# A change to a kernel

A Trainium2 kernel in Tile. Each change is traced through the code before it is run; then its result is given, and at the end why.

## The inputs

From the reference program:

~~~python
D_MODEL = 1024
BATCH = 1
SEQ = 1024
DEPTH = 1
CHUNK = 64
MEM_TOKENS = 256
SSM_WIDTH = D_MODEL // 2
SSM_GROUP_CH = 16
SSM_GROUPS = SSM_WIDTH // SSM_GROUP_CH
SSM_STATE = 64
FOX_WIDTH = D_MODEL - SSM_WIDTH
FOX_HEAD_DIM = 64
FOX_HEADS = FOX_WIDTH // FOX_HEAD_DIM
Q_BLOCK = 128
IN_PROJ_COLS = SSM_WIDTH + 3 * FOX_WIDTH + FOX_HEADS
XA_HEADS = 4
XA_HEAD_DIM = D_MODEL // XA_HEADS
FFN_HIDDEN = int(math.ceil(8 * D_MODEL / 3 / 256) * 256)
RMS_EPS = 1e-6
NEG_INF = -1e30
DT_MIN = 1e-3
DT_MAX = 1e-1
kernel_name = "hybrid_s5_fox_memxattn_block"
~~~

The reference program's inputs, by name, type and shape:

~~~text
x: float32 [1, 1024, 1024]
mem: float32 [1, 256, 1024]
mix_pre_g: float32 [1024]
w_in: float32 [1024, 2056]
ssm_a_re: float32 [32, 64]
ssm_a_im: float32 [32, 64]
ssm_log_dt: float32 [32]
ssm_b_re: float32 [32, 64, 16]
ssm_b_im: float32 [32, 64, 16]
ssm_c_re: float32 [32, 16, 64]
ssm_c_im: float32 [32, 16, 64]
ssm_d: float32 [512]
ssm_glu_w: float32 [512, 512]
ssm_glu_b: float32 [512]
fox_f_bias: float32 [8]
ssm_out_g: float32 [512]
fox_out_g: float32 [512]
w_out: float32 [1024, 1024]
mix_post_g: float32 [1024]
xa_pre_g: float32 [1024]
mem_g: float32 [1024]
xa_wq: float32 [1024, 1024]
xa_wkv: float32 [1024, 2048]
xa_wo: float32 [1024, 1024]
xa_post_g: float32 [1024]
ffn_pre_g: float32 [1024]
w_gate: float32 [1024, 2816]
w_up: float32 [1024, 2816]
w_down: float32 [2816, 1024]
ffn_post_g: float32 [1024]
~~~

## The kernel

This version passes the check below. Parts that the changes do not touch are left out, as marked.

~~~python
from contextlib import ExitStack
import concourse.bass as bass
import concourse.tile as tile
from concourse import mybir
from concourse.masks import make_identity
from concourse._compat import with_exitstack
F32 = mybir.dt.float32
F32R = mybir.dt.float32r
BF16 = mybir.dt.bfloat16
AF = mybir.ActivationFunctionType
ALU = mybir.AluOpType
PSUM = bass.MemoryType.PSUM
DRAM = bass.MemoryType.DRAM
P = 128
S = 1024
D = 1024
KT = D // P
NT = S // P
EPS = 1e-6
NEG = -1e30
NH = 8
NG = 32
NP = NG // 2
L = 8
NC = S // L
XH = 4
NF = 22
TWO_PI = 6.283185307179586
C1 = 6.28125
C2 = TWO_PI - C1
MAGIC = 12582912.0
RATE = 1.02
HP = 16 * (L - 1)
V1_AT = (2, 1, 1, 1, 1)
HID = ("11", "12", "22", "S1", "S2", "S3", "S4")
EVB = 13
OPB = 10
WARM = 11
def bc(ap, axis, n):
    ap = ap.unsqueeze(axis)
    shape = list(ap.shape)
    shape[axis] = n
    return ap.broadcast_to(shape)
@with_exitstack
def layer(ctx: ExitStack, tc: tile.TileContext, a, out):
    nc = tc.nc
    dve, act, pool, pe, sp = nc.vector, nc.scalar, nc.gpsimd, nc.tensor, nc.sync
    const = ctx.enter_context(tc.tile_pool(name="const", bufs=1))
    small = ctx.enter_context(tc.tile_pool(name="small", bufs=3))
    slabp = ctx.enter_context(tc.tile_pool(name="slabp", bufs=16))
    front = ctx.enter_context(ExitStack())
    t4 = front.enter_context(tc.tile_pool(name="t4", bufs=1))
    rawp = front.enter_context(tc.tile_pool(name="rawp", bufs=2))
    whlp = front.enter_context(tc.tile_pool(name="whlp", bufs=3))
    psg = ctx.enter_context(tc.tile_pool(name="psg", bufs=4, space=PSUM))
    two = ctx.enter_context(ExitStack())
    pss = two.enter_context(tc.tile_pool(name="pss", bufs=2, space=PSUM))
    dram = ctx.enter_context(tc.tile_pool(name="dram", bufs=1, space=DRAM))
    def slab(shape, dt=F32R):
        return slabp.tile(shape, dt, name="slab", tag="slab")
    def whl(shape, dt=F32R):
        return whlp.tile(shape, dt, name="whl", tag="whl")
    def raw(shape):
        return rawp.tile(shape, F32, name="raw", tag="raw")
    def g_ps(shape):
        return psg.tile(shape, F32, name="g", tag="g")
    def s_ps(shape):
        return pss.tile(shape, F32, name="s", tag="s")
    def sm(n, name):
        return small.tile([P, n], F32, name=name, tag=name)
    ident = const.tile([P, P], F32, name="ident")
    make_identity(nc, ident)
    identb = const.tile([P, P], BF16, name="identb")
    dve.tensor_copy(identb, ident)
    ones = const.tile([P, 1], F32, name="ones")
    dve.memset(ones, 1.0)
    epsc = const.tile([P, 2], F32, name="epsc")
    for i in range(2):
        dve.memset(epsc[:, i:i + 1], (EPS, 4 * EPS)[i])
    maskb = const.tile([P, P], BF16, name="maskb")
    pool.memset(maskb, 0.0)
    pool.affine_select(out=maskb, in_=maskb, pattern=[[-1, P]], compare_op=ALU.is_ge,
                       fill=-NEG, base=0, channel_multiplier=1)
    gains = const.tile([P, 6, KT], F32, name="gains")
    with tc.high_priority(offset=2 * 5000):
        sp.dma_start(out=gains, in_=a["gains"])
    g_mix, g_xa, g_mem, g_out, g_pre_ffn = (gains[:, i, :] for i in range(5))
    glub = const.tile([P, 4], F32, name="glub")
    sp.dma_start(out=glub, in_=a["glu_b"])
    dve.tensor_scalar(out=glub, in0=glub, scalar1=0.5, scalar2=None, op0=ALU.mult)
    r_s = const.tile([P, NT], F32, name="r_s")
    r_f = const.tile([P, NT], F32, name="r_f")
    fb = const.tile([8, 1], F32, name="fb")
    sp.dma_start(out=fb, in_=a["f_bias"])
    def split(hi, lo, src, mul=None, lo_eng=None):
        first = act.activation(out=hi, in_=src, func=AF.Copy, scale=1.0 if mul is None else mul)
        if mul is None:
            (lo_eng or dve).tensor_tensor(out=lo, in0=src, in1=hi.bitcast(F32), op=ALU.subtract)
        else:
            dve.scalar_tensor_tensor(out=lo, in0=src, scalar=mul, in1=hi.bitcast(F32),
                                     op0=ALU.mult, op1=ALU.subtract)
        return first
    def mm3(ps, lh, ll, rh, rl, first, last):
        pe.matmul(ps, lh, rh, start=first, stop=False)
        pe.matmul(ps, lh, rl, start=False, stop=False)
        pe.matmul(ps, ll, rh, start=False, stop=last)
    def rsqrt_mean(r, ss, n, eps=EPS, ahead=None):
# ... lines 108 to 127 left out
    fetched = []
    stA, stB, stC = pool, pool, pool
    def tables(name):
        tc.keep_in_program_order(act.preload_act_table_set(name))
    def load_w(src, shape, first=0, stage=None):
        w = tt(stage, [P, D]) if stage else raw([P, D])
        hl = whl([P, 2, D])
        if not first:
            fetched.append(sp.dma_start(out=w, in_=src))
        for cs in (slice(0, first), slice(first, D)):
            if cs.start < cs.stop:
                if first:
                    sp.dma_start(out=w[:, cs], in_=src[:, cs])
                with tc.high_priority(offset=boost):
                    split(hl[:, 0, cs], hl[:, 1, cs], w[:, cs])
        v = hl.rearrange("p t (a b) -> p t a b", b=shape)
        return v[:, 0], v[:, 1]
    def row_bcast(r, n, wide=False):
        rb = tt("yt", [P, n * P]) if n == 2 else tt("d", [P, n * P])
        halves = [s_ps([P, n * P])] if wide else [g_ps([P, min(4, n) * P]) for _ in range(0, n, 4)]
        for j in range(n):
            ps = halves[0][:, j * P:(j + 1) * P] if wide else halves[j // 4][:, (j % 4) * P:(j % 4 + 1) * P]
            pe.transpose(ps, r[:, j:j + 1].broadcast_to([P, P]), ident)
        for j in range(0, n, 4):
            cs = slice(j * P, min(j + 4, n) * P)
            act.activation(out=rb[:, cs], in_=halves[0][:, cs] if wide else halves[j // 4], func=AF.Copy)
        return rb
    qk_d = dram.tile([8, 2, P, S], F32, name="qk_d")
    v_d = dram.tile([NT, P, 512], F32, name="v_d")
    h_d = dram.tile([16, NG, HP + P], F32, name="h_d")
    T_d = dram.tile([2, P, 16 * P], F32, name="T_d")
    nc_d = dram.tile([NH, S], F32, name="nc_d")
    t1_d = dram.tile([L, NC, D], F32, name="t1_d")
    kv_d = dram.tile([16, P, 256], F32, name="kv_d")
    wof_d = dram.tile([4, P, D], F32, name="wof_d")
    x1_d = dram.tile([NT, P, D], F32, name="x1_d")
    x2_d = dram.tile([NT, P, D], F32, name="x2_d")
    t_d = dram.tile([8, P, 4, 512], F32, name="t_d")
    hs_d = dram.tile([len(HID), NF // 2, P, 512], F32, name="hs_d")
    wt_d = dram.tile([NF // 2, P, 2, 2, 512], F32, name="wt_d")
    wd_d = dram.tile([2, 2, NF // 2, P, 512], F32, name="wd_d")
    BUFS = {"a": 2, "b": 2, "c": 3, "d": 1, "e": 1, "t2": 3, "yt": 2}
    def tt(tag, shape=None, dt=F32):
        return t4.tile(shape or [P, S], dt, name=tag, tag=tag, bufs=BUFS[tag])
    def t2t(shape, dt=F32):
        return tt("t2", shape, dt)
    def x_fetch(xts, k, n=1):
        x2t = slab([P, 2, S], F32) if k % 2 == 0 else xts[-1][0]
        xts.append((x2t, x2t[:, k % 2]))
        for cs in (slice(i * S // n, (i + 1) * S // n) for i in range(n)):
            sp.dma_start(out=xts[k][1][:, cs], in_=a["xT"][k * P:(k + 1) * P, cs])
    def x_split(xts, xs, k, n=1):
        for cs in (slice(i * S // n, (i + 1) * S // n) for i in range(n)):
            hi = split(xs[0][k][:, cs], xs[1][k][:, cs], xts[k][1][:, cs], g_mix[:, k:k + 1])
        return hi
    def x_square(xts, acc, k):
        if k == 0:
            act.activation(out=acc, in_=xts[k][1], func=AF.Square)
        else:
            sq = tt("b")
            act.activation(out=sq, in_=xts[k][1], func=AF.Square)
            dve.tensor_tensor(out=acc, in0=acc, in1=sq, op=ALU.add)
    def by_chunk(x):
        return x.rearrange("p (c j) -> p j c", j=L)
    def x_stats(acc):
        r = const.tile([P, L], F32, name="r_x")
        ps = s_ps([P, L])
        for j in range(L):
            pe.matmul(ps[:, j:j + 1], acc[:, j * P:(j + 1) * P], ones[:, 0:1], start=True, stop=True)
        rsqrt_mean(r, ps, D)
        return r, row_bcast(r, L, True)
    def token_sums(sv, sq):
        n = sv.shape[1]
        ps = g_ps([P, n])
        for j in range(n):
            pe.matmul(ps[:, j:j + 1], sq[:, j * P:(j + 1) * P], ones[:, 0:1], start=True, stop=True)
        dve.tensor_copy(sv, ps)
    def proj_tile(w, xH, xL, evac, ahead=False):
        halves = []
        for h in range(2):
            hs = slice(h * 512, (h + 1) * 512)
            ps = g_ps([P, 512])
            for k in range(KT):
                mm3(ps, w[0][:, k], w[1][:, k], xH[k][:, hs], xL[k][:, hs], k == 0, k == KT - 1)
            halves.append((h, hs, ps))
            if ahead:
# ... lines 214 to 220 left out
    def u_load(k):
        w = raw([P, 512])
        sp.dma_start(out=w, in_=a["w_u"][k])
        hl = whl([P, 2, 512])
        split(hl[:, 0], hl[:, 1], w)
        return hl
    def u_part(banks, k, w, xh, xl):
        for j, ps in enumerate(banks):
            mm3(ps, xh[:, j * P:(j + 1) * P], xl[:, j * P:(j + 1) * P], w[:, 0], w[:, 1], k == 0, k == KT - 1)
    def u_keep(us, banks):
        for j, ps in enumerate(banks):
            p = ps.rearrange("c (g i) -> c g i", i=16)
            act.activation(out=us[0][:, :, L - 1 - j], in_=p[:, 0:16], func=AF.Copy)
            done = dve.tensor_copy(us[1][:, :, L - 1 - j], p[:, 16:32])
            if j == 3:
                last = done
        return us, last
    def u_scale(us, r):
        for j in range(L):
            a_, b_ = (u[:, :, L - 1 - j] for u in us)
            act.activation(out=a_, in_=a_, func=AF.Copy, scale=r[:, j:j + 1])
            dve.tensor_scalar(out=b_, in0=b_, scalar1=r[:, j:j + 1], scalar2=None, op0=ALU.mult)
    def qk_tile(i, xH, xL, rb, ahead=False):
        hl = tt("a", [P, S], F32R)
        o = hl.bitcast(F32)
        def evac(h, hs, ps):
            dve.scalar_tensor_tensor(out=by_chunk(o)[:, 4 * h:4 * h + 4], in0=ps.rearrange("p (j c) -> p j c", j=4),
                                     scalar=-0.125 if i < 4 else 1.0,
                                     in1=rb[0][:, hs].rearrange("p (j c) -> p j c", j=4), op0=ALU.mult, op1=ALU.mult)
        yield from proj_tile(load_w(a["w_f"][i], P), xH, xL, evac, ahead)
        for h in range(2):
            hs = slice(h * 512, h * 512 + 512)
            hi = t2t([P, 512], F32R)
            split(hi, hl[:, hs], o[:, hs])
            stA.dma_start(out=qk_d[i, 0, :, hs], in_=hi.bitcast(F32))
        stA.dma_start(out=qk_d[i, 1], in_=o)
    def v_tiles(c, xH, xL, r):
        if c == 0:
            ws = load_vf()
            ftok = tt("yt", [P, NT, NH])
            gate.append(ftok)
        else:
            ws = [load_w(a["w_v"][2 * c + kk], 256) for kk in range(2)]
        n = 256 + (NH if c == 0 else 0)
        for j in range(NT):
            ts = slice(j * P, (j + 1) * P)
            ps = g_ps([P, n])
            for k in range(KT):
                wh, wl = ws[k // 4]
                mm3(ps, xH[k][:, ts], xL[k][:, ts], wh[:, k % 4], wl[:, k % 4], k == 0, k == KT - 1)
            vf = t2t([P, 256])
            with tc.high_priority(offset=boost):
                act.activation(out=vf, in_=ps[:, 0:256], func=AF.Copy, scale=r[:, j:j + 1])
# ... lines 274 to 277 left out
    def load_vf():
        ws = []
        wg = raw([P, KT, NH])
        sp.dma_start(out=wg, in_=a["w_g"])
        for kk in range(2):
            w = raw([P, 4, 256])
            sp.dma_start(out=w.rearrange("p a b -> p (a b)"), in_=a["w_v"][kk])
            hl = whl([P, 2, 4, 256 + NH])
            with tc.high_priority(offset=boost):
                split(hl[:, 0, :, 0:256], hl[:, 1, :, 0:256], w)
                split(hl[:, 0, :, 256:], hl[:, 1, :, 256:], wg[:, 4 * kk:4 * kk + 4])
            ws.append((hl[:, 0], hl[:, 1]))
        return ws
    def f_gate(ftok):
        ps = s_ps([P, S])[0:NH]
        for j in range(NT):
            pe.transpose(ps[:, j * P:(j + 1) * P], ftok[:, j], ident)
        f, fl = ps, tt("a", [NH, S])
        dve.tensor_scalar(out=f, in0=ps, scalar1=fb, scalar2=None, op0=ALU.add)
        f = f.rearrange("p (j c) -> p c j", j=L)
# ... lines 298 to 304 left out
    def cmul(o_re, o_im, x_re, x_im, y_re, y_im, t):
        dve.tensor_tensor(out=t[0], in0=x_re, in1=y_re, op=ALU.mult)
        dve.tensor_tensor(out=t[1], in0=x_im, in1=y_im, op=ALU.mult)
        dve.tensor_tensor(out=t[2], in0=x_re, in1=y_im, op=ALU.mult)
        dve.tensor_tensor(out=t[3], in0=x_im, in1=y_re, op=ALU.mult)
        dve.tensor_tensor(out=o_re, in0=t[0], in1=t[1], op=ALU.subtract)
        dve.tensor_tensor(out=o_im, in0=t[2], in1=t[3], op=ALU.add)
    def ssm():
# ... lines 313 to 319 left out
        are, aim, dt = cols[0], cols[1], cols[2]
# ... lines 321 to 323 left out
        AW = sp3[:, 0:288].rearrange("p (k t q) -> p k t q", t=2, q=16)
        AP = sp3[:, 288:672].rearrange("p (k t q) -> p k t q", t=2, q=16)
        AR = sp3[:, 672:928].rearrange("p (k t q) -> p k t q", t=2, q=16)
# ... lines 327 to 351 left out
        def powers(W, top):
            def mul(o, x, y):
                cmul(W[:, o, 0], W[:, o, 1], W[:, x, 0], W[:, x, 1], W[:, y, 0], W[:, y, 1], tm)
            mul(2, 1, 1)
            mul(3, 2, 1)
            mul(4, 2, 2)
            for k in range(5, 9):
                mul(k, k - 4, 4)
            for k in range(9, top + 1):
                mul(k, k - 1, 8)
# ... lines 362 to 390 left out
        BR, BI = bc(Bre, 2, L), bc(Bim, 2, L)
# ... lines 392 to 411 left out
        U = [slab([P, 16, NC], F32) for _ in range(2)]
# ... lines 413 to 421 left out
        V = [slab([P, NP, NC], F32) for _ in range(2)]
# ... lines 423 to 439 left out
        def outputs():
            bd = tt("e", [P, 2, NP, 32])
            pool.memset(bd, 0.0)
            for ri, B in ((0, Bre), (1, Bim)):
                for g2 in range(2):
                    r_ = slice(g2 * 64, g2 * 64 + 64)
                    act.activation(out=bd[r_, ri, :, g2 * 16:g2 * 16 + 16], in_=B[r_], func=AF.Copy)
            for hf in range(2):
                c_re, c_im = (slab([P, 8, 9, 16], F32) for _ in range(2))
                for qh in range(2):
# ... lines 450 to 452 left out
                    CR, CI = bc(cre[:, qs], 2, 9), bc(cim[:, qs], 2, 9)
# ... lines 454 to 489 left out
        zero = sp2[:, 832:832 + HP]
        pool.memset(zero, 0.0)
        for i in range(4):
            sp.dma_start(out=h_d.rearrange("i g k -> (i g) k")[i * P:(i + 1) * P, 0:HP], in_=zero)
# ... lines 494 to 519 left out
        def carry(out, x, y, add):
            n = list(x[0].shape)
            size = n[1] * n[2] * (n[3] if len(n) > 3 else 1)
            st = tt("b", [P, 4, size])
            m = [st[:, i].rearrange("p (q a b) -> p q a b", q=n[1], a=n[2]) if len(n) > 3
                 else st[:, i].rearrange("p (q a) -> p q a", q=n[1]) for i in range(4)]
            for i, (u, w) in enumerate(((0, 0), (1, 1), (0, 1), (1, 0))):
                dve.tensor_tensor(out=m[i], in0=x[u], in1=y[w], op=ALU.mult)
            dve.tensor_tensor(out=m[0], in0=m[0], in1=m[1], op=ALU.subtract)
            dve.tensor_tensor(out=m[2], in0=m[2], in1=m[3], op=ALU.add)
            for t in range(2):
                dve.tensor_tensor(out=out[t], in0=m[2 * t], in1=add[t], op=ALU.add)
# ... lines 532 to 548 left out
        SS = [slab([P, 16, NC], F32) for _ in range(2)]
        for hf in range(2):
# ... lines 551 to 556 left out
            C_ = [bc(c[:, qs], 2, 7) for c in (cr, ci)]
            A_ = [bc(AP[:, 1:8, t, qs].rearrange("p k q -> p q k"), 3, 16) for t in range(2)]
# ... lines 559 to 564 left out
                dve.tensor_tensor(out=t_, in0=t_, in1=Vk[ri][:, qs, 0:7], op=ALU.add)
                for g2 in range(2):
                    act.activation(out=Sv[ri * 64:ri * 64 + 64, :, g2, 1:8], in_=t_[g2 * 64:g2 * 64 + 64], func=AF.Copy)
                yield
        mid, tl = slab([P, 16, P], F32), tt("d", [P, 8, P])
        T = [[tq, mid[:, 0:8]], [mid[:, 8:16], tl]]
        for hf in range(2):
            for b in range(2):
                if hf + b:
                    sp.dma_start(out=T[hf][b].rearrange("p g k -> p (g k)"), in_=T_d[hf, :, b * 8 * P:(b + 1) * 8 * P])
        ssm_made.extend((U, T, SS, mo))
    def ssm_out():
        U, T, SS, mo = ssm_made
        for s_ in range(2):
            go = slab([P, 2, L, P], F32)
            with tc.high_priority(offset=boost):
                for b in range(4):
                    ps = g_ps([P, 4, NC])
                    for g in range(4):
                        pe.matmul(ps[:, g], U[s_][:, 4 * b + g], T[s_][b // 2][:, 4 * (b % 2) + g], start=True, stop=False)
                        pe.matmul(ps[:, g], SS[s_][:, 4 * b + g], mo[s_][:, 4 * b + g], start=False, stop=True)
                    g_ = act.activation(out=go[:, b // 2].rearrange("c j (g i) -> c g j i", i=16)[:, 4 * (b % 2):4 * (b % 2) + 4],
                                        in_=ps.rearrange("c g (j i) -> c g j i", i=16), func=AF.Gelu_apprx_tanh)
                    if (s_, b) == (0, 3):
                        last.append(g_)
            yield
            for ft in range(2):
                hl = slab([P, 2, S])
                for b in range(2):
                    tp = g_ps([P, 4, NC])
                    for j in range(4):
                        pe.transpose(tp[:, j], go[:, ft, 4 * b + j], ident)
                    cs = slice(512 * b, 512 * b + 512)
                    split(hl[:, 0, cs], hl[:, 1, cs], tp.rearrange("p j c -> p (j c)"))
                gl.append(hl)
                yield
    def glu_weight(i):
        w = raw([P, 2, 512])
        sp.dma_start(out=w, in_=a["glu_w"][i])
        hl = whl([P, 2, 2, 512])
        split(hl[:, 0], hl[:, 1], w)
        gw.append(hl)
    def glu(ys):
        glu_weight(1)
        sv = const.tile([P, NT], F32, name="sv_s")
        acc = tt("d")
        for ct in range(4):
            cs = slice(ct * P, (ct + 1) * P)
            hl = slab([P, 2, S])
            for h in range(2):
                hs = slice(h * 512, h * 512 + 512)
                ps = g_ps([P, 512])
                for k in range(4):
                    w = gw[k // 2]
                    mm3(ps, w[:, 0, k % 2, cs], w[:, 1, k % 2, cs], gl[k][:, 0, hs], gl[k][:, 1, hs], k == 0, k == 3)
                th, y = t2t([P, 512]), t2t([P, 512])
                act.activation(out=th, in_=ps, func=AF.Tanh, scale=0.5, bias=glub[:, ct:ct + 1])
                dve.tensor_tensor(out=y, in0=gl[ct][:, 0, hs].bitcast(F32), in1=gl[ct][:, 1, hs].bitcast(F32), op=ALU.add)
                dve.scalar_tensor_tensor(out=y, in0=th, scalar=1.0, in1=y, op0=ALU.add, op1=ALU.mult)
                split(hl[:, 0, hs], hl[:, 1, hs], y, g_out[:, ct:ct + 1])
                if ct == 0:
                    act.activation(out=acc[:, hs], in_=y, func=AF.Square)
                else:
                    act.activation(out=th, in_=y, func=AF.Square)
                    dve.tensor_tensor(out=acc[:, hs], in0=acc[:, hs], in1=th, op=ALU.add)
                if h == 1:
                    ys.append(hl)
                yield
        ys_stat.append((sv, acc))
    def glu_stats():
        (sv, acc), = ys_stat
        token_sums(sv, acc)
        tables("natural_log_exp_and_others")
        rsqrt_mean(r_s, sv, 512, 4 * EPS)
    def behind():
        return tc.issue_after(last[-1].ins)
    def fox(yf):
        heads, units, pts = {}, {}, {}
        sv = const.tile([P, NT], F32, name="sv_f")
        def prepare(h):
            r0 = (h % 2) * 64
            qs = tt("a", [P, S], F32R)
            ka = slab([P, 2, S])
            ncb = tt("b")
            sp.dma_start(out=ncb, in_=nc_d[h:h + 1, :].broadcast_to([P, S]))
            heads[h] = (qs, ka, ncb)
            q, k = qs.bitcast(F32), ka.bitcast(F32)
            for t in range(2):
                sp.dma_start(out=q[t * 64:t * 64 + 64], in_=qk_d[h // 2, t, r0:r0 + 64])
            for rr in (0, 64):
                sp.dma_start(out=k[rr:rr + 64], in_=qk_d[4 + h // 2, :, r0:r0 + 64].rearrange("t p s -> p t s"))
        def scores(h, t):
            qs, ka, ncb = heads[h]
            ke = (t + 1) * P
            ps = s_ps([P, S])
            qt = qs[:, t * P:(t + 1) * P]
            for c0 in range(0, ke, 512):
                c1 = min(ke, c0 + 512)
                dg = c1 == ke
                pe.matmul(ps[:, c0:c1], qt, ka[:, 0, c0:c1], start=True, stop=False)
                pe.matmul(ps[:, c0:c1], qt, ka[:, 1, c0:c1], start=False, stop=not dg)
                if dg:
                    pe.matmul(ps[:, ke - P:ke], identb, maskb, start=False, stop=True)
            sc = tt("c")
            nlr = sm(3, "nlr")
            nm, l, rl = (nlr[:, i:i + 1] for i in range(3))
            dve.tensor_tensor_reduce(out=sc[:, :ke], in0=ps[:, :ke], in1=ncb[:, :ke], scale=1.0,
                                     scalar=3e38, op0=ALU.add, op1=ALU.min, accum_out=nm)
            last.append(act.activation(out=sc[:, :ke], in_=sc[:, :ke], func=AF.Exp, scale=-1.0, bias=nm, accum_out=l))
            dve.reciprocal(out=rl, in_=l)
            dve.tensor_scalar(out=sc[:, :ke], in0=sc[:, :ke], scalar1=rl, scalar2=None, op0=ALU.mult)
            units[h, t] = sc
        def turn(h, t):
            odd = t % 2
            if t in (0, 2, 6):
                p = slab([P, 8, 256], F32)
                if t == 0:
                    pts[h, 0], pts[h, 2] = p[:, 0:2], p[:, 2:8]
                else:
                    pts[h, t // 2] = p
            pt = pts[h, t // 2]
            sc = units.pop((h, t))
            for k0 in range(0, t + 1, 4):
                n = min(4, t + 1 - k0)
                tp = g_ps([P, 4, P])
                for k in range(n):
                    pe.transpose(tp[:, k], sc[:, (k0 + k) * P:(k0 + k + 1) * P], ident)
                o = pt[:, k0:k0 + n, odd * P:(odd + 1) * P]
                if h > 1 and (t + k0 // 4) % 2:
                    dve.tensor_copy(o, tp[:, :n])
                else:
                    act.activation(out=o, in_=tp[:, :n], func=AF.Copy)
        def values(hp, qc):
            yp = g_ps([P, 256])
            nk = 2 * qc + 2
            for k in range(nk):
                c0 = P if k == nk - 1 else 0
                for hh in range(2):
                    w = vs[hp // 2][:, k, (hp % 2) * P + hh * 64:(hp % 2) * P + hh * 64 + 64]
                    pe.matmul(yp[hh * 64:hh * 64 + 64, c0:], w, pts[2 * hp + hh, qc][:, k, c0:],
                              start=k == 0, stop=k == nk - 1, tile_position=(0, 64 * hh))
            qs_ = slice(qc * 256, qc * 256 + 256)
            if qc == 0:
                yf.append(slab([P, 2, S]))
                if hp == 0:
                    totals.append(tt("d"))
            total, = totals
            split(yf[hp][:, 0, qs_], yf[hp][:, 1, qs_], yp, g_out[:, 4 + hp:5 + hp])
            if hp == 0:
                act.activation(out=total[:, qs_], in_=yp, func=AF.Square)
            else:
                sq = tt("yt", [P, 256])
                act.activation(out=sq, in_=yp, func=AF.Square)
                pool.tensor_tensor(out=total[:, qs_], in0=total[:, qs_], in1=sq, op=ALU.add)
        def load_v(c):
            v = slab([P, NT, 256], F32)
            sp.dma_start(out=v, in_=v_d[:, :, c * 256:c * 256 + 256].rearrange("j p c -> p j c"))
            vs[c] = v
        seq = [(h, t) for h in range(NH) for t in range(NT)]
        totals = []
        lag = 2
        vs = {}
        prepare(0)
        load_v(0)
        for n in range(-lag, len(seq) + 1):
            if n + lag < len(seq):
                h, t = seq[n + lag]
                scores(h, t)
                if t == 1 and h + 1 < NH:
                    prepare(h + 1)
                if (h, t) == (3, 5):
                    load_v(1)
            if 0 <= n < len(seq):
                h, t = seq[n]
                turn(h, t)
            yield
            if 0 < n:
                h, t = seq[n - 1]
                if t % 2 and h % 2:
                    values(h // 2, t // 2)
        token_sums(sv, totals[0])
        rsqrt_mean(r_f, sv, 512)
    def out_ssm(ys):
        for c in range(2):
            ws = [load_w(a["w_out_s"][2 * c + kk], 512) for kk in range(2)]
            held = []
            for j in range(NT):
                ts = slice(j * P, (j + 1) * P)
                ps = g_ps([P, 512])
                for k in range(4):
                    wh, wl = ws[k // 2]
                    mm3(ps, ys[k][:, 0, ts], ys[k][:, 1, ts], wh[:, k % 2], wl[:, k % 2], k == 0, k == 3)
                    if k == 1:
                        yield
                held.append((j, ps))
                if c + j == 0:
                    yield
                    continue
                if c == 0 and j == 1:
                    glu_stats()
                for j_, ps in held:
                    o = t2t([P, 512])
                    act.activation(out=o, in_=ps, func=AF.Copy, scale=r_s[:, j_:j_ + 1])
                    stB.dma_start(out=t1_d[j_][:, c * 512:c * 512 + 512], in_=o)
                held = []
                yield
    def drain(*gens):
        gens = [g for g in gens if g is not None]
        while gens:
            for g in list(gens):
                try:
                    next(g)
                except StopIteration:
                    gens.remove(g)
    def step(g, n=1):
        for _ in range(n):
            if next(g, "end") == "end":
                return
    ys, yf, gl, ys_stat, r_mem, gate, ssm_made, last, gw = [], [], [], [], [], [], [], [], []
    def mem_stats():
        ss = const.tile([P, 2], F32, name="ss_mem")
        for j in range(2):
            m = raw([P, D])
            sp.dma_start(out=m, in_=a["mem"][j * P:(j + 1) * P, :])
            act.activation(out=m, in_=m, func=AF.Square, accum_out=ss[:, j:j + 1])
        r = const.tile([P, 2], F32, name="r_mem")
        rsqrt_mean(r, ss, D)
        return r
    def in_proj():
        r_mem.append(mem_stats())
        yield from k4
        for i in range(1, 4):
            yield from qk_tile(i + 4, xH, xL, rb)
            if i == 3:
                with tc.issue_after(fetched[-1].ins):
                    for j in range(4):
                        sp.dma_start(out=wof_d[j], in_=a["w_out_f"][j])
        for n, _ in enumerate(v_tiles(0, xH, xL, r_x)):
            if n % 2:
                yield
        f_gate(gate[0])
        for i in range(4):
            yield from qk_tile(i, xH, xL, rb)
        drain(gs)
        go = ssm_out()
        for i, n in enumerate(V1_AT):
            step(v1, n)
            if i == 2:
                glu_weight(0)
            step(go)
        drain(go)
    def paced(main, *side):
        for n, _ in enumerate(main):
            for gen, first, rate in side:
                if n >= first:
                    step(gen, int((n + 1 - first) * rate) - int((n - first) * rate))
    with tc.high_priority(offset=4 * boost):
        tables("exp_and_others")
    gs = ssm()
    step(gs)
    with tc.high_priority(offset=boost):
        xts = []
        x_fetch(xts, 0, 0)
        xs = [[slab([P, 2, S]) for _ in range(KT // 2)] for _ in range(2)]
        xH, xL = ([x[k // 2][:, k % 2] for k in range(KT)] for x in xs)
        acc_x = tt("d")
        def x_half(i):
            cs = slice(i * 512, i * 512 + 512)
            sp.dma_start(out=xts[0][1][:, cs], in_=a["xT"][0:P, cs])
            return split(xH[0][:, cs], xL[0][:, cs], xts[0][1][:, cs], g_mix[:, 0:1])
        banks = [g_ps([P, 512]) for _ in range(4)]
        banks += [b[:, h * 512:h * 512 + 512] for b in (s_ps([P, S]) for _ in range(2)) for h in range(2)]
        still = tt("yt", [P, 512], BF16)
        dve.memset(still, 0.0)
        for _ in range(WARM):
            pe.matmul(banks[0], still[:, 0:P], still, start=True, stop=True)
        x_half(0)
        ws = [u_load(0)]
        x_half(1)
        u_part(banks, 0, ws[0], xH[0], xL[0])
        for k in range(1, KT):
            x_fetch(xts, k)
            ws.append(u_load(k))
            x_split(xts, (xH, xL), k)
            u_part(banks, k, ws[k], xH[k], xL[k])
            x_square(xts, acc_x, k - 1)
        x_square(xts, acc_x, KT - 1)
        us = [slab([P, 16, L, 16], F32) for _ in range(2)]
        for t in us:
            dve.memset(t[:, 0, 0, 0:1], 0.0)
        u_c, kept = u_keep(us, banks)
        step(gs)
        with tc.issue_after(kept.ins):
            step(gs, 2)
        rb = []
        k4 = qk_tile(4, xH, xL, rb, ahead=True)
        step(k4)
        r_x, row = x_stats(acc_x)
        rb.append(row)
        u_scale(u_c, r_x)
    v1 = v_tiles(1, xH, xL, r_x)
    pace = [3] * 4 + [2] * 8 + [0] * 8 + [1]
    for n, _ in enumerate(in_proj()):
        step(gs, pace[n] if n < len(pace) else 0)
    tables("exp_and_others")
    def gain_row(i, tag):
        g = tt(tag)
        sp.dma_start(out=g, in_=a["post_g"][i:i + 1, :].broadcast_to([P, D]))
        return g
    def mem_load(r, out):
        rb = row_bcast(r, 2)
        yield
        mh, ml = slab([P, KT, 256]), slab([P, KT, 256])
        for k in range(0, KT, 4):
            m = raw([P, 4, 256])
            sp.dma_start(out=m, in_=a["memT"].rearrange("(k p) m -> p k m", p=P)[:, k:k + 4])
            for kk in range(4):
                with behind():
                    split(mh[:, k + kk], ml[:, k + kk], m[:, kk], g_mem[:, k + kk:k + kk + 1])
                if kk % 2:
                    yield
        out.extend((mh, ml, rb))
    def mem_tile(i, mh, ml, rb):
        wh, wl = load_w(a["wkv"][i], P, stage="e" if i % 3 == 2 else None)
        ps = g_ps([P, 256])
        for k in range(KT):
            mm3(ps, wh[:, k], wl[:, k], mh[:, k], ml[:, k], k == 0, k == KT - 1)
        o = t2t([P, 256])
        dve.tensor_tensor(out=o, in0=ps, in1=rb, op=ALU.mult)
        stB.dma_start(out=kv_d[i], in_=o)
    def fillers():
        yield from v1
        yield from glu(ys)
        mem = []
        rows = out_ssm(ys)
        step(rows)
        yield
        loads = mem_load(r_mem[0], mem)
        for n in range(2 * NT - 1):
            step(rows)
            if n >= 5:
                step(loads)
            yield
        for i in range(16):
            mem_tile(i, *mem)
            yield
        yield from rows
        yield from build_a(0)
    Ah, Al = {}, {}
    x_read = [None, None]
    def build_a(c):
        for t in range(2):
            Ah[c, t], Al[c, t] = slab([P, 4, 512]), slab([P, 4, 512])
        for h in range(2):
            hd = 2 * c + h
            kh = tt(("ea", "eb")[c][h], [P, 2, 2, 256], F32R)
            kr = kh[:, 1].bitcast(F32)
            with tc.issue_after(x_read[0].ins) if c else ExitStack():
                sp.dma_start(out=kr, in_=kv_d[2 * hd:2 * hd + 2].rearrange("d p m -> p d m"))
            with tc.issue_after(x_read[1].ins) if c else ExitStack():
                split(kh[:, 0], kh[:, 1], kr)
            wq = [load_w(a["wqT"][2 * hd + d], P) for d in range(2)]
            ms = slice(h * 256, h * 256 + 256)
            for ft in range(0, KT, 2):
                ps = g_ps([P, 2, 256])
                for f in range(2):
                    for d in range(2):
                        mm3(ps[:, f], wq[d][0][:, ft + f], wq[d][1][:, ft + f], kh[:, 0, d], kh[:, 1, d], d == 0, d == 1)
                for f in range(2):
                    split(Ah[c, ft // 4][:, ft % 4 + f, ms], Al[c, ft // 4][:, ft % 4 + f, ms], ps[:, f],
                          g_xa[:, ft + f:ft + f + 1])
                yield
    gp = fillers()
    paced(fox(yf), (gp, 0, RATE))
    drain(gp)
    two.close()
    psx = ctx.enter_context(tc.tile_pool(name="psx", bufs=4, space=PSUM))
    def x_ps(shape):
        return psx.tile(shape, F32, name="x", tag="x")
    wo = []
    for i in range(4):
        hl = slab([P, 2, D])
        w = hl[:, 1].bitcast(F32)
        wo_read = sp.dma_start(out=w, in_=wof_d[i])
        split(hl[:, 0], hl[:, 1], w)
        wo.append(hl)
    g_mp = row_bcast(gains[:, 5], KT)
    VW = {}
    def value_weights(h):
        vh, vl = t2t([P, 2, 256], F32R), t2t([P, 2, 256], F32R)
        vr = vl.bitcast(F32)
        sp.dma_start(out=vr, in_=kv_d[8 + 2 * h:8 + 2 * h + 2].rearrange("d p m -> p d m"))
        with tc.high_priority(offset=boost):
            split(vh, vl, vr)
        wo_ = [load_w(a["wo"][2 * h + d], 512) for d in range(2)]
        for mt in range(2):
            VW[2 * h + mt] = slab([P, 2, D])
        for c in range(2):
            tiles = [(mt, (x_ps if h == 3 else g_ps)([P, 512])) for mt in range(2)]
            for d in range(2):
                for mt, ps in tiles:
                    ms = slice(mt * P, mt * P + P)
                    mm3(ps, vh[:, d, ms], vl[:, d, ms], wo_[d][0][:, c], wo_[d][1][:, c], d == 0, d == 1)
                    yield
            for mt, ps in tiles:
                split(VW[2 * h + mt][:, 0, c * 512:c * 512 + 512], VW[2 * h + mt][:, 1, c * 512:c * 512 + 512], ps)
    def first_values():
        for h in range(2):
            yield from value_weights(h)
    between = first_values()
    kept = {}
    for n, j in enumerate((3, 4, 5, 6, 7, 0, 1, 2)):
        ts = slice(j * P, (j + 1) * P)
        t = tt("ab"[n % 2])
        with tc.issue_after(wo_read.ins) if n else ExitStack():
            for i in range(2):
                sp.dma_start(out=t[64 * i:64 * i + 64], in_=t1_d.rearrange("j (k s) d -> s k j d", s=16)[2 * j + i])
        xt = tt("ec"[n % 4 > 0])
        with tc.issue_after(wo_read.ins):
            x_read[0] = sp.dma_start(out=xt, in_=a["x"][ts, :])
        ss4, ss, r = sm(4, "ss4"), sm(1, "ss"), sm(1, "r")
        for h in range(2):
            hs = slice(h * 512, h * 512 + 512)
            ps = x_ps([P, 512])
            for k in range(4):
                mm3(ps, yf[k][:, 0, ts], yf[k][:, 1, ts], wo[k][:, 0, hs], wo[k][:, 1, hs], k == 0, k == 3)
            dve.scalar_tensor_tensor(out=t[:, hs], in0=ps, scalar=r_f[:, j:j + 1], in1=t[:, hs], op0=ALU.mult, op1=ALU.add)
            for q in range(2 * h, 2 * h + 2):
                act.activation(out=tt("yt", [P, 256]), in_=t[:, q * 256:q * 256 + 256], func=AF.Square,
                               accum_out=ss4[:, q:q + 1])
            pool.tensor_tensor(out=t[:, hs], in0=t[:, hs], in1=g_mp[:, hs], op=ALU.mult)
            step(between)
        dve.tensor_reduce(out=ss, in_=ss4, op=ALU.add, axis=mybir.AxisListType.X)
        x_read[1] = rsqrt_mean(r, ss, D)[0]
        dve.scalar_tensor_tensor(out=xt, in0=t, scalar=r, in1=xt, op0=ALU.mult, op1=ALU.add)
        if j < 3:
            kept[j] = xt
        else:
            stC.dma_start(out=x1_d[j], in_=xt)
    drain(between)
    def transpose_split(src, dst_h, dst_l):
        for k0 in range(0, KT, 4):
            tp = g_ps([P, 4, P])
            for k in range(4):
                pe.transpose(tp[:, k], src[:, (k0 + k) * P:(k0 + k + 1) * P], ident)
            split(dst_h(k0), dst_l(k0), tp)
    g_xp = gain_row(1, "d")
    r3 = const.tile([P, NT], F32, name="r3")
    xT, xr, pts, x1_read = {}, {}, {}, {}
    def xa_prep(j):
        if j in kept:
            x1 = kept.pop(j)
        else:
            x1 = tt("c")
            x1_read[j] = sp.dma_start(out=x1, in_=x1_d[j])
        ss, r = sm(1, "ss"), sm(1, "rxa")
        xT[j] = whl([P, 2, KT, P])
        act.activation(out=xT[j][:, 0].rearrange("p k t -> p (k t)"), in_=x1, func=AF.Square, accum_out=ss)
        rsqrt_mean(r, ss, D)
        dve.tensor_scalar(out=r, in0=r, scalar1=1.0 / 16.0, scalar2=None, op0=ALU.mult)
        xr[j] = x1, r
    def xa_turn(j):
        transpose_split(xr[j][0], lambda k: xT[j][:, 0, k:k + 4], lambda k: xT[j][:, 1, k:k + 4])
    def xa_scores(j, c):
        ps = x_ps([P, 2, 256])
        o = ps.rearrange("p h m -> p (h m)")
        cs = slice(c * 512, c * 512 + 512)
        for k in range(KT):
            mm3(o, xT[j][:, 0, k], xT[j][:, 1, k], Ah[c, k // 4][:, k % 4], Al[c, k // 4][:, k % 4], k == 0, k == KT - 1)
        stats = sm(8, "xst")
        mx, nb, l, rl = (stats[:, 2 * i:2 * i + 2] for i in range(4))
        r = xr[j][1]
        if c == 0:
            pts[j] = tt("b", [P, XH, 256])
        pt = pts[j]
        dve.tensor_reduce(out=mx, in_=ps, op=ALU.max, axis=mybir.AxisListType.X)
        dve.tensor_scalar(out=nb, in0=mx, scalar1=r, scalar2=-1.0, op0=ALU.mult, op1=ALU.mult)
        for h in range(2):
            act.activation(out=pt[:, 2 * c + h], in_=ps[:, h], func=AF.Exp, scale=r, bias=nb[:, h:h + 1],
                           accum_out=l[:, h:h + 1])
        dve.reciprocal(out=rl, in_=l)
        for h in range(2):
            dve.tensor_scalar(out=pt[:, 2 * c + h], in0=pt[:, 2 * c + h], scalar1=rl[:, h:h + 1], scalar2=None, op0=ALU.mult)
    def xa_pt(j):
        pT = whl([P, 2, KT, P])
        transpose_split(pts[j].rearrange("p h m -> p (h m)"), lambda k: pT[:, 0, k:k + 4], lambda k: pT[:, 1, k:k + 4])
        pts[j] = pT, tt("a"), sm(2, "ss2")
    def xa_values(j, cc, between=None):
        pT, t, ss2 = pts[j]
        ops = {c: g_ps([P, 512]) for c in cc}
        with ExitStack() as stack:
            for k in range(KT):
                if k == 5 and between:
                    stack.enter_context(tc.issue_after(between().ins))
                for c in cc:
                    cs = slice(c * 512, c * 512 + 512)
                    mm3(ops[c], pT[:, 0, k], pT[:, 1, k], VW[k][:, 0, cs], VW[k][:, 1, cs], k == 0, k == KT - 1)
        for c in cc:
            xa_out(t, ss2, c, ops[c])
    def xa_out(t, ss2, c, ops):
        cs = slice(c * 512, c * 512 + 512)
        act.activation(out=t[:, cs], in_=ops, func=AF.Square, accum_out=ss2[:, c:c + 1])
        dve.tensor_tensor(out=t[:, cs], in0=ops, in1=g_xp[:, cs], op=ALU.mult)
# ... lines 1068 to 1081 left out
    NAMES = ("11", "21", "22", "12", "T3", "T2", "T4", "T1")
    hB, tail, R = {}, [None, None], {}
    def hslab(name):
        hB[name] = slab([P, 4, 512]), slab([P, 4, 512])
    def hload(name, after=True):
        head = slice(0, (4 if name == "T1" else 3) * P)
        hi, lo = (x[:, :, head] for x in hB[name])
        sp.dma_start(out=lo.bitcast(F32), in_=t_d[NAMES.index(name)][:, :, head])
        with ExitStack() as stack:
            if after:
                for last in tail:
                    stack.enter_context(tc.issue_after(last.ins))
            split(hi, lo, lo.bitcast(F32))
    def ffn_turn(j):
        p, odd = j // 2, j % 2
# ... lines 1097 to 1105 left out
        def done(name, src):
            if direct and name != "T1":
                hi, lo = hB[name]
                split(hi[:, :, cs], lo[:, :, cs], src)
            else:
                stC.dma_start(out=t_d[NAMES.index(name)][:, :, cs], in_=src)
        if not odd:
            R[p] = r
            done("11", r[:, 0])
# ... lines 1115 to 1120 left out
        for name, x, y in (("T3", b22, b12), ("T1", b12, b11), ("T2", b22, "T1"), ("T4", b21, "T2")):
            y = t[y] if isinstance(y, str) else y
            if name == "T4" and not direct:
                for k in (slice(0, 2), slice(2, 4)):
                    q = tt("yt", [P, 2, P])
                    dve.tensor_tensor(out=q, in0=x[:, k], in1=y[:, k], op=ALU.subtract)
                    stC.dma_start(out=t_d[NAMES.index(name)][:, k, cs], in_=q)
                continue
            t[name] = t2t([P, 4, P])
            dve.tensor_tensor(out=t[name], in0=x, in1=y, op=ALU.subtract)
            done(name, t[name])
    keys = build_a(1)
    drain(value_weights(2))
    step(keys, KT // 2)
# ... lines 1135 to 1142 left out
    GU = ("w_gate", "w_up")
    plain = {}
    def plain_w(m, f):
        h = load_w(a[GU[m]][f], P)
        plain[m, f] = [[x[:, 4 * n:4 * n + 4] for x in h] for n in range(2)]
# ... lines 1148 to 1172 left out
    def turn(j):
        with tc.high_priority(offset=boost):
            return ffn_turn(j)
# ... lines 1176 to 1182 left out
    NPAIR = NF // 2
    def product(ps, w, name, first):
        (wh, wl), (bh, bl) = w, hB[name]
        for k in range(4):
            for n, (x, y) in enumerate(((wh, bh), (wh, bl), (wl, bh))):
                pe.matmul(ps, x[:, k], y[:, k], start=first and k + n == 0, stop=k == 3 and n == 2,
                          skip_group_check=not first)
    class Products:
        def __init__(self, i, m):
            self.i, self.m, self.b = i, m, {}
        def bank(self, n):
            if n not in self.b:
                self.b[n] = (x_ps if n in (1, 3) else g_ps)([P, 512])
            return self.b[n]
        def keep(self, n):
            t = ev()
            kept_bank[0] = act.activation(out=t, in_=self.b[n], func=AF.Copy)
            return t
        def add(self, n, t, new=True):
            o = ev() if new else t
            self.added = dve.tensor_tensor(out=o, in0=self.b[n], in1=t, op=ALU.add)
            return o
        def p1(self, w):
            product(self.bank(1), w, "11", True)
        def p2(self, w):
            product(self.bank(1), w, "21", False)
    def ev():
        return evp.tile([P, 512], F32, name="ev", tag="ev")
    def plain_product(f, t):
        ps = (g_ps if t else x_ps)([P, 512])
        for n, name in enumerate((("11", "21"), ("12", "22"))[t]):
            product(ps, plain[0, f][n], name, n == 0)
        hid[f, t] = ev()
        with tc.issue_after(tail[0].ins):
            act.activation(out=hid[f, t], in_=ps, func=AF.Silu)
    def finish_hid(i, f, t, u):
        h = hid[f, t]
        dve.tensor_tensor(out=h, in0=u, in1=h, op=ALU.mult)
        if (f, t) != (0, 1):
            hid_store(i, "%d%d" % (t + 1, f + 1), h)
    def hid_store(i, name, t):
        stC.dma_start(out=hs_d[HID.index(name), i], in_=t)
    def hid_sums(i):
        a11, a12, a21, a22 = hid.pop((0, 0)), hid.pop((1, 0)), hid.pop((0, 1)), hid.pop((1, 1))
        t = {}
        for name, x, y, fn in (("S3", a11, a21, ALU.subtract), ("S1", a21, a22, ALU.add),
                               ("S2", "S1", a11, ALU.subtract), ("S4", a12, "S2", ALU.subtract)):
            t[name] = ev()
            x, y = (t[v] if isinstance(v, str) else v for v in (x, y))
            dve.tensor_tensor(out=t[name], in0=x, in1=y, op=fn)
            hid_store(i, name, t[name])
    def wd_copy(k):
        p = k // 2
        for f, h in ((0, 0), (1, 0), (1, 1))[2 * (k % 2):2 + k % 2]:
            with tc.issue_after(x1_read[min(3 + k // 4, 7)].ins):
                sp.dma_start(out=wd_d[f, h, p], in_=a["w_down"][2 * p + f][:, h * 512:h * 512 + 512])
    def wd_sums(k):
        p, cs = k // 2, slice(k % 2 * 256, k % 2 * 256 + 256)
        w = wtp.tile([P, 2, 2, 256], F32, name="wt", tag="wt")
        for f in range(2):
            sp.dma_start(out=w[:, f], in_=a["w_down"][2 * p + f].rearrange("p (h c) -> p h c", c=512)[:, :, cs])
        b11, b12, b21, b22 = w[:, 0, 0], w[:, 0, 1], w[:, 1, 0], w[:, 1, 1]
        with tc.issue_after(made[0].ins) if made[0] else ExitStack():
            for o, x, y in ((b11, b12, b11), (b12, b22, b12), (b22, b22, b11), (b21, b21, b22)):
                pool.tensor_tensor(out=o, in0=x, in1=y, op=ALU.subtract)
            stC.dma_start(out=wt_d[p, :, :, :, cs], in_=w)
    for name in NAMES[4:7]:
# ... lines 1250 to 1254 left out
    tile_pool = lambda name, bufs: fst.enter_context(tc.tile_pool(name=name, bufs=bufs, reuse_waits="tile"))
    evp, ssp, opp, wtp = (tile_pool("evp", EVB), tile_pool("ssp", 3), tile_pool("opp", OPB), tile_pool("wtp", 1))
    hid, made, kept_bank = {}, [None], [None]
    def op(src):
        o = opp.tile([P, 2, 4, P], F32R, name="op", tag="op")
        split(o[:, 0], o[:, 1], src)
        return o[:, 0], o[:, 1]
    def operands(i, m, engine=None, held=None):
# ... lines 1263 to 1266 left out
        s2, s3, s4 = (ssp.tile([P, 4, P], F32, name="ss", tag="ss") for _ in range(3))
        s1 = a21
        def sub(o, x, y, fn=ALU.subtract):
            if engine:
                engine.tensor_tensor(out=o, in0=x, in1=y, op=fn)
            else:
                made[0] = pool.tensor_tensor(out=o, in0=x, in1=y, op=fn)
        o = {"11": op(a11)} if i else {}
        sub(s3, a11, a21)
# ... lines 1276 to 1280 left out
        def rest():
            if held is not None:
                o["S3"] = op(s3)
            o["S4"] = op(s4)
            if i:
                o["12"] = op(a12)
            o["S2"] = op(s2)
            o["22"] = op(a22)
            o["S1"] = op(s1)
# ... lines 1290 to 1294 left out
    def gate_up(i, m, w, q, held=()):
# ... lines 1296 to 1352 left out
        held = []
# ... lines 1354 to 1363 left out
    lp = lambda name, bufs: lst.enter_context(tc.tile_pool(name=name, bufs=bufs, reuse_waits="tile"))
    cp, bp, accp, gp_ = lp("cp", 5), lp("bp", 2), lp("accp", 1), lp("gp", 1)
    g_fq = gp_.tile([P, D], F32, name="g_fq")
    sp.dma_start(out=g_fq, in_=a["post_g"][3:4, :].broadcast_to([P, D]))
    ssq = gp_.tile([P, 2, 4, 2], F32, name="ssq")
    acc = [[accp.tile([P, D], F32, name=f"acc{t}{j}") for j in range(4)] for t in range(2)]
    T_AT = {"T1": (0, 0), "T3": (0, 1), "T4": (1, 0), "T2": (1, 1)}
    def down_operands(x, w, p):
        n = min(2, NPAIR - p)
        f, h = T_AT[w] if w in T_AT else (int(w[1]) - 1, int(w[2]) - 1)
        xo, wo = slab([P, 2, n, 512]), slab([P, 2, n, 512])
        xl, wl = xo[:, 1].bitcast(F32), wo[:, 1].bitcast(F32)
        sp.dma_start(out=xl, in_=hs_d[HID.index(x), p:p + n].rearrange("n p c -> p n c"))
        src = wt_d[p:p + n, :, f, h] if w in T_AT else wd_d[f, h, p:p + n]
        sp.dma_start(out=wl, in_=src.rearrange("n p c -> p n c"))
        with tc.issue_after(kept_bank[0].ins) if x == "11" and p else ExitStack():
            split(xo[:, 0], xo[:, 1], xl)
            split(wo[:, 0], wo[:, 1], wl)
        return [(xo[:, :, k], wo[:, :, k]) for k in range(n)]
    LO, HI = slice(0, 512), slice(512, 1024)
    scaled = []
    def square(t, j, h, src):
        sq = bp.tile([P, 512], F32, name="sq", tag="sq")
        act.activation(out=sq, in_=src, func=AF.Square, accum_out=ssq[:, t, j, h:h + 1])
    def quarter(t, j, hs):
        c = acc[t][j][:, hs]
        square(t, j, 0 if hs is LO else 1, c)
        if (t, j) == (1, 3) and hs is LO:
            scaled.append(bp.tile([P, 512], F32, name="sq", tag="sq"))
            dve.tensor_tensor(out=scaled[0], in0=c, in1=g_fq[:, hs], op=ALU.mult)
        else:
            pool.tensor_tensor(out=c, in0=c, in1=g_fq[:, hs], op=ALU.mult)
    def add(o, ps, t):
        dve.tensor_tensor(out=o, in0=ps, in1=t, op=ALU.add)
# ... lines 1398 to 1419 left out
    def finish(t, j):
        tile_ = slice((2 * j + t) * P, (2 * j + t + 1) * P)
        r = sm(1, "r")
        x2 = cp.tile([P, D], F32, name="x2", tag="x2")
# ... lines 1424 to 1427 left out
        for hs in (LO, HI):
            c = scaled[0] if last and hs is LO else acc[t][j][:, hs]
            dve.scalar_tensor_tensor(out=x2[:, hs], in0=c, scalar=r, in1=x2[:, hs], op0=ALU.mult, op1=ALU.add)
            if last:
                sp.dma_start(out=out[tile_, hs], in_=x2[:, hs])
        if not last:
            sp.dma_start(out=out[tile_, :], in_=x2)
    DOWN = ((1, "11", "B11", None), (6, "S2", "T2", None), (2, "12", "B21", 1), (5, "S1", "T1", 6),
            (7, "S3", "T3", None), (3, "S4", "B22", None), (4, "22", "T4", 7))
    banks = {}
    for n, x, w, onto in DOWN:
# ... lines 1439 to 1442 left out
        def times(p, j):
            (xo, wo), js = ops[p], slice(j * P, j * P + P)
            ends = (onto is None and p == 0, p == NPAIR - 1)
            for k, (u, v) in enumerate(((0, 0), (0, 1), (1, 0))):
                pe.matmul(banks[n][j], xo[:, u, js], wo[:, v], start=ends[0] and k == 0, stop=ends[1] and k == 2,
                          skip_group_check=onto is not None)
        if n == 4:
            for j in range(4):
# ... lines 1451 to 1463 left out
    def cols(w):
        k, n = w.shape
        return c(w.reshape(k // P, P, n // P, P).transpose(2, 1, 0, 3).reshape(n // P, P, k))
    def pairs(v):
        return v.reshape((NP, 2, 64) + v.shape[2:]).transpose((1, 2, 0) + tuple(range(3, v.ndim + 1))).reshape(P, -1)
    def kt(g):
        return g.reshape(-1, P).T
# ... lines 1471 to 1496 left out
def kernel(**inputs):
    import numpy as np
    import concourse.bacc as bacc
    from concourse.bass_utils import run_bass_kernel_spmd
    arrays = lay_out({k: np.asarray(v) for k, v in inputs.items()})
    nc = bacc.Bacc("TRN2", target_bir_lowering=False, num_devices=1)
    aps = {k: nc.dram_tensor(f"in_{k}", v.shape, mybir.dt.from_np(v.dtype), kind="ExternalInput").ap()
           for k, v in arrays.items()}
    out = nc.dram_tensor("out_0_dram", (S, D), F32, kind="ExternalOutput").ap()
# ... lines 1506 to 1510 left out
~~~

## The check

Each version is built for the chip and then run in the instruction-level simulator with its race detector on. The run must end, and the outputs must be finite and agree with the reference within bounds. A version can fail by a data race, a semaphore race, a deadlock, NaN or inf, wrong values, a read of memory that it has not written, or a refusal by the build. The simulator fills memory that was never written with NaN and refuses most reads of bytes that still belong to an earlier tile. Tile gives a tile its slot at its first write; tiles of one tag take their slots in the order in which the code first writes them, while other ready work may be reordered; a deadlock over slots is found when the kernel is built. The race detector takes semaphore waits and drains, with what follows from them, as order. Queue order serves between TensorE's matmuls and transposes, except in the row-tile case below; on another engine it does not order a compute instruction's write after an earlier compute instruction's read, whatever the distance. It also counts as data races, when nothing orders them, two engines on one PSUM bank and 32-partition quadrant, reads included; two matmuls from different row tiles of one tiling mode into one bank and quadrant; and two Pool instructions in which different Q7 cores both read or both write the same 16 partitions, the cores being counted from each operand's start partition. A wait on an engine's compute instruction covers its earlier compute instructions. Most reads of SBUF or PSUM bytes last written under another tensor's name are refused, padding included.

## Change 1, to the kernel above

~~~diff
--- before.py
+++ after.py
@@ -908,8 +908,8 @@
         for i in range(16):
             mem_tile(i, *mem)
             yield
+        yield from build_a(0)
         yield from rows
-        yield from build_a(0)
     Ah, Al = {}, {}
     x_read = [None, None]
     def build_a(c):
@@ -917,19 +917,23 @@
             Ah[c, t], Al[c, t] = slab([P, 4, 512]), slab([P, 4, 512])
         for h in range(2):
             hd = 2 * c + h
-            kh = tt(("ea", "eb")[c][h], [P, 2, 2, 256], F32R)
-            kr = kh[:, 1].bitcast(F32)
+            if c or not h:
+                kh = tt("eb"[h], [P, 2, 2, 256], F32R)
+                kh = kh[:, 0], kh[:, 1]
+            else:
+                kh = t2t([P, 2, 256], F32R), t2t([P, 2, 256], F32R)
+            kr = kh[1].bitcast(F32)
             with tc.issue_after(x_read[0].ins) if c else ExitStack():
                 sp.dma_start(out=kr, in_=kv_d[2 * hd:2 * hd + 2].rearrange("d p m -> p d m"))
             with tc.issue_after(x_read[1].ins) if c else ExitStack():
-                split(kh[:, 0], kh[:, 1], kr)
+                split(*kh, kr)
             wq = [load_w(a["wqT"][2 * hd + d], P) for d in range(2)]
             ms = slice(h * 256, h * 256 + 256)
             for ft in range(0, KT, 2):
                 ps = g_ps([P, 2, 256])
                 for f in range(2):
                     for d in range(2):
-                        mm3(ps[:, f], wq[d][0][:, ft + f], wq[d][1][:, ft + f], kh[:, 0, d], kh[:, 1, d], d == 0, d == 1)
+                        mm3(ps[:, f], wq[d][0][:, ft + f], wq[d][1][:, ft + f], kh[0][:, d], kh[1][:, d], d == 0, d == 1)
                 for f in range(2):
                     split(Ah[c, ft // 4][:, ft % 4 + f, ms], Al[c, ft // 4][:, ft % 4 + f, ms], ps[:, f],
                           g_xa[:, ft + f:ft + f + 1])
~~~

### Trace

1. The diff, hunk by hunk.
 - `fillers`: `yield from build_a(0)` now runs before the rest of `rows`, the generator `out_ssm(ys)`.
 - `build_a` tiles: for c=0, h=0 tag "e" (`"eb"[0]`) is unchanged; for c=0, h=1 tag "a" gives way to two "t2" tiles of [P,2,256] F32R; for c=1 tags "e","b" remain ("eb"[0], "eb"[1]).
 - `kh` becomes a pair; `kr`, `split` and the `mm3` operands follow it.

2. Shapes. For c or not h, `kh = kh[:, 0], kh[:, 1]`, each [P,2,256]; `kr = kh[1].bitcast(F32)` has the bytes that `kh[:, 1].bitcast(F32)` had. The operand `kh[0][:, d]` is [P,256], as was `kh[:, 0, d]`. In the other branch each tile is 2*256*4 = 2048 bytes, and tag "t2" already holds [P,512] F32 (`t2t([P, 512])`), also 2048. Nothing grows. The tag width may be set by `t2t([P, 4, P])`, again 2048. The same pair form occurs in `value_weights`: `vh, vl = t2t([P, 2, 256], F32R), t2t([P, 2, 256], F32R)`.

3. Does the in-place split read stale bytes? `split(hi=kh[0], lo=kh[1], src=kr)`: ACT reads kr and writes kh[0]; DVE computes lo = src − hi elementwise, in place over src. With separate tiles the DMA writes kh[1] first, so kh[1] takes its slot before kh[0]. Both are written under their own names before a read, so this closes.

4. Slots of "t2": BUFS 3. kh of h=1 holds two slots from its first write until the last mm3 of h=1 (ft=6). One slot remains for others. Which code takes t2 in that span? If `rows` were pending, `out_ssm` would take `o = t2t([P, 512])`, one at a time, but here `yield from build_a(0)` is exclusive among the fillers, so `rows` is not interleaved. `fox` uses tags a, c, b, yt, d and slab, not t2: prepare takes "a" and "b", scores "c", values "yt". Thus no t2 cycle appears inside the span.

5. How much of `rows` is left at that point? Count the yields of `out_ssm`. Per j: one at k==1, then one at the end (or the extra `yield` with `continue` for c+j==0). So two per j, 8 j, two c: 32 yields. `step(rows)` first takes 1; the loop runs 2*NT−1 = 15 more, in total 16. That stops after c=0, j=7's last yield. The remaining 16 yields are all of c=1: its `load_w(a["w_out_s"][2 * c + kk], 512)` and all eight j follow. So the order change moves the whole c=1 half behind build_a(0).

6. Does build_a(0) read anything that `rows` writes? It reads `kv_d[2*hd..]` for hd 0 and 1, i.e. kv_d[0..3], written by `mem_tile` i=0..3 just before; Tile tracks that DRAM dependence on dram tiles. It reads wqT, g_xa. `t1_d[...][:, 512:]` from c=1 is read only after `two.close()`, at `sp.dma_start(out=t[64 * i:64 * i + 64], in_=t1_d...)`, after `drain(gp)`. This holds in program order.

7. whl slots: bufs 3. build_a(0) per h loads two whl tiles; h=1's two come while h=0's pair is released after its mm3s, earlier in program order. Then `out_ssm` c=1 loads two; a use of c=1's pair comes after build_a's last use. No unit holds more than two at once; nothing waits on a later reader. raw: each is consumed by its split. Closed.

8. Slabs: 16. build_a takes 4 slabs at its start, (Ah, Al)(0, t). Formerly `ys` (4 slabs) were dead by then; now `rows` c=1 still reads `ys[k]` after build_a. Every slab slot is 8192 bytes, so slots are what counts. Live claims during `fox` once build_a(0) has begun come from `ka`, `pts` (three per head: t = 0, 2, 6), `yf[hp]`, `v`, `ys` and now Ah/Al.

9. Where is `fox` when build_a(0) starts? Part of `v_tiles` is left out; taking one yield per j, v1 has about 2 left (8 − sum(V1_AT) = 6). Then 8 (glu) + 1 + 15 + 16 gives about 42 yields, so build_a starts near m=42, n=40: turn(5,0). RATE 1.02 gives one step per turn. The rest of `rows` runs from about n=47 to n=62, in head 7.

10. First trip, n=40..42: ys 4, yf 2, v 1, ka 2 (heads 5, 6), pts of head 4 three and head 5 one: 13. Ah[0,0], Al[0,0] make 15, turn(5,2) 16, and Ah[0,1], Al[0,1] at ft=4 want 18. Is that already a cycle? `values(2,1)` can still run its matmuls into the fourth "g" bank and release pts[4,1] and pts[5,1], so work moved ahead may rescue this point. It does not settle the matter.

11. Later trip, n=56, turn(7,0): Ah/Al 4 (kept until `xa_scores`), ys 4 (c=1 unfinished), yf 3, v 1, ka of head 7 one, pts of head 6 three: 16. The slab for `pts[7, 0]` is the seventeenth. Head 6's pts need `values(3, …)`, which need pts of head 7. The `ka` of head 7 needs scores to (7,7). `ys` could be released.

12. Can `rows` finish alone? It needs "g" banks, four, first written in code order. Turns (7,0), (7,1), (7,2) hold three with `act.activation(out=o, ...)` or the DVE copy waiting for a slab. Next in "g" order stands `yp` of values(3,0), whose first matmul reads pts[7,0]; it cannot write. `rows` banks for the last j stand behind it, near n=60..62. So ys is not released, and the wait closes on itself.

13. In the old order, build_a(0) began after the last read of ys: at head 7, Ah/Al 4 + yf 4 + v 1 + ka 1 + pts 6 = 16 at most, which fits. The moved line adds exactly ys' four.

14. Ranking: the tile change is sound; the slab cycle, from the moved `yield from build_a(0)`, is met when the kernel is built. The exact turn depends on unseen yields of `v_tiles`, but a small shift leaves ys and Ah/Al overlapping through heads 6 and 7. The forecast is a deadlock over slots.

Verdict before the run: it deadlocks (chance of passing: 12 in 100).

### Result

The version deadlocked.

~~~text
DeadlockException: Deadlock detected!
Tile raw_5443 (needed by I-5445, InstDMACopy from kernel.py::136) is waiting for a slot of tag 'raw' (without tag= or offset=, a tile's tag is its name) of pool 'rawp' (bufs=2); all of that tag's slots are held by raw_5162, raw_5438.
Tile whl_5163 (needed by I-5165, InstActivation from kernel.py::96) is waiting for a slot of tag 'whl' (without tag= or offset=, a tile's tag is its name) of pool 'whlp' (bufs=3); all of that tag's slots are held by whl_4567, whl_4572, whl_5158.
Tile slab_4876 (needed by I-4881, InstActivation from kernel.py::696) is waiting for a slot of tag 'slab' (without tag= or offset=, a tile's tag is its name) of pool 'slabp' (bufs=16); all of that tag's slots are held by slab_2398, slab_2473, slab_2557, slab_2646, slab_2802, slab_3432, slab_3450, slab_4209, slab_4210, slab_4211, slab_4212, slab_4315, slab_4593, slab_4661, slab_4770, slab_4830.
Tile g_4983 (needed by I-4984, InstMatmult from kernel.py::691) is waiting for a slot of tag 'g' (without tag= or offset=, a tile's tag is its name) of pool 'psg' (bufs=4); all of that tag's slots are held by g_4877, g_4891, g_4914, g_4957.
If the tiles on a line above must be live at the same time, raise bufs= for their tag or give some of them another tag.
  line 1510, in kernel: with tile.TileContext(nc, schedule_with_timeline_sim=True) as tc:
~~~

## Why change 1 failed

Another version passed the same check. Against the failing version:

~~~diff
--- before.py
+++ after.py
@@ -672,7 +672,8 @@
                                      scalar=3e38, op0=ALU.add, op1=ALU.min, accum_out=nm)
             last.append(act.activation(out=sc[:, :ke], in_=sc[:, :ke], func=AF.Exp, scale=-1.0, bias=nm, accum_out=l))
             dve.reciprocal(out=rl, in_=l)
-            dve.tensor_scalar(out=sc[:, :ke], in0=sc[:, :ke], scalar1=rl, scalar2=None, op0=ALU.mult)
+            (pool if h == NH - 1 else dve).tensor_scalar(out=sc[:, :ke], in0=sc[:, :ke], scalar1=rl, scalar2=None,
+                                                         op0=ALU.mult)
             units[h, t] = sc
         def turn(h, t):
             odd = t % 2
@@ -908,8 +909,8 @@
         for i in range(16):
             mem_tile(i, *mem)
             yield
+        yield from rows
         yield from build_a(0)
-        yield from rows
     Ah, Al = {}, {}
     x_read = [None, None]
     def build_a(c):
@@ -917,23 +918,19 @@
             Ah[c, t], Al[c, t] = slab([P, 4, 512]), slab([P, 4, 512])
         for h in range(2):
             hd = 2 * c + h
-            if c or not h:
-                kh = tt("eb"[h], [P, 2, 2, 256], F32R)
-                kh = kh[:, 0], kh[:, 1]
-            else:
-                kh = t2t([P, 2, 256], F32R), t2t([P, 2, 256], F32R)
-            kr = kh[1].bitcast(F32)
+            kh = tt(("ea", "eb")[c][h], [P, 2, 2, 256], F32R)
+            kr = kh[:, 1].bitcast(F32)
             with tc.issue_after(x_read[0].ins) if c else ExitStack():
                 sp.dma_start(out=kr, in_=kv_d[2 * hd:2 * hd + 2].rearrange("d p m -> p d m"))
             with tc.issue_after(x_read[1].ins) if c else ExitStack():
-                split(*kh, kr)
+                split(kh[:, 0], kh[:, 1], kr)
             wq = [load_w(a["wqT"][2 * hd + d], P) for d in range(2)]
             ms = slice(h * 256, h * 256 + 256)
             for ft in range(0, KT, 2):
                 ps = g_ps([P, 2, 256])
                 for f in range(2):
                     for d in range(2):
-                        mm3(ps[:, f], wq[d][0][:, ft + f], wq[d][1][:, ft + f], kh[0][:, d], kh[1][:, d], d == 0, d == 1)
+                        mm3(ps[:, f], wq[d][0][:, ft + f], wq[d][1][:, ft + f], kh[:, 0, d], kh[:, 1, d], d == 0, d == 1)
                 for f in range(2):
                     split(Ah[c, ft // 4][:, ft % 4 + f, ms], Al[c, ft // 4][:, ft % 4 + f, ms], ps[:, f],
                           g_xa[:, ft + f:ft + f + 1])
~~~

The changed line runs `yield from build_a(0)` before the rest of `rows`. The pool `slabp` has 16 slots. `build_a` takes four slabs (`Ah`, `Al`; slab_4209 to slab_4212 in the message), which live until `xa_scores`. The c=1 half of `out_ssm` has not finished, so the four `ys` slabs stay live too.

With three `yf`, one `v` and the three `pts` slabs of head 6 that makes 15. The `pts` slab of `turn(7, 0)` (slab_4830) fills the pool. slab_4876, needed by I-4881, `act.activation(out=o, in_=tp[:, :n], func=AF.Copy)` in `turn`, gets none.

The four "g" banks then stay held, so g_4983 for `pe.transpose` waits. `rows` needs a "g" bank to finish and release `ys`, which closes the circle. The whl and raw lines are likely consequences. The message gives only ids for the held tiles; tiles and instructions share one count, and counting through the printed lines gives these tiles.

Deciding rule, from the message and the check: a tile waits until a slot of its tag is released. Putting `yield from rows` first again lets `ys` end before `Ah` and `Al` start; this cures it. The passing version also restores the `kh` tile and moves one `tensor_scalar` of the last head to `pool`; neither takes or releases a slab. In the passing kernel that order protected the same lines.

On a chip. The build stops while the instructions are being ordered, so no program exists and nothing reaches a chip.

The trace in hindsight. The forecast was right. Step 11 decided it: Ah/Al and `ys` live together. Step 9 is false in "from about n=47 to n=62, in head 7": n=47 is (5, 7), n=48 to 55 is head 6, and head 7 starts at n=56. Step 12 names the wrong waiter in "Next in "g" order stands `yp`": the message's waiting bank, g_4983, belongs to a `pe.transpose`, that of `turn(7, 5)` by the count. Step 12 is also false in "Turns (7,0), (7,1), (7,2) hold three": by the count the held banks are those of `turn(7, 2)`, `turn(7, 3)` and the `yp` of `values(3, 0)` and `values(3, 1)`. The first matmul of `values(3, 0)` reads `pts[6, 0]`, not `pts[7, 0]`, so `yp` could be written. Step 11 blames `pts[7, 0]` and counts the `ka` of head 7 among the sixteen. Exactly three transposes fit between g_4877 and I-4881, so slab_4876 is the slab of a turn with t = 2, and the id spacing makes it `turn(7, 2)`; `pts[7, 0]` had its slot, and no held id fits that `ka`. Step 9 rested on a guess about left-out `v_tiles`. The result settles step 10's doubt: all four Ah/Al slabs got slots, so the build passed that point. The "t2" tiles of step 4 are absent from the message.

To carry over. When a generator that allocates long-lived tiles is moved ahead of one that still reads older tiles of the same tag, add up the slots of that tag over the new overlap, and check whether the older reader can finish with the other tags' slots held.
